# A change to a kernel

A Trainium2 kernel in Tile. Each change is traced through the code before it is run; then its result is given, and at the end why.

## The inputs

From the reference program:

~~~python
D_MODEL = 1024
BATCH = 1
SEQ = 512
DEPTH = 2
GRID_W = 64
CTX_LEN = 256
D_MIX = D_MODEL
CONV_W = D_MIX // 4
CONV_GROUPS = 4
CONV_K = 31
GLA_W = D_MIX // 4
GLA_HEADS = 4
GLA_DV = GLA_W // GLA_HEADS
GLA_DK = GLA_DV // 2
GLA_RANK = 16
GLA_GATE_NORM = 16.0
GLA_CHUNK = 64
ATT_W = D_MIX - CONV_W - GLA_W
HEAD_DIM = 64
N_HEADS = ATT_W // HEAD_DIM
N_KV_HEADS = 2
Q_BLOCK = 128
ROPE_BASE = 10000.0
ROT_FREQS = HEAD_DIM // 4
D_FF = 2816
N_MOD = 9
EPS = 1e-6
IN_SIZES = (CONV_W, CONV_W, GLA_HEADS * GLA_DK, GLA_HEADS * GLA_DK, GLA_W, GLA_W,
            GLA_RANK, GLA_RANK, ATT_W, N_KV_HEADS * HEAD_DIM, N_KV_HEADS * HEAD_DIM)
IN_WIDTH = sum(IN_SIZES)
kernel_name = "hymba_style_conv_gla_gqa_macaron_dit"
_drawn_inputs = setup_inputs
def setup_inputs(seed: int = 0) -> dict:
    key = jax.random.key(seed)
    ks = jax.random.split(key, 20)
    nrm = lambda k, shape, s: jax.random.normal(k, shape, jnp.float32) * s
    D = D_MODEL
    return {
        "x": nrm(ks[0], (BATCH, SEQ, D), 1.0),
        "c": nrm(ks[1], (BATCH, D), 1.0),
        "ctx": nrm(ks[2], (BATCH, CTX_LEN, D), 1.0),
        "c_ctx": nrm(ks[3], (D,), 1.0),
        "w_ada": nrm(ks[4], (DEPTH, D, N_MOD * D), 0.5 * D ** -0.5),
        "b_ada": nrm(ks[5], (DEPTH, N_MOD * D), 0.02),
        "g_norm": 1.0 + nrm(ks[6], (DEPTH, 3, D), 0.02),
        "w_ffn_in": nrm(ks[7], (DEPTH, 2, D, 2 * D_FF), D ** -0.5),
        "w_ffn_out": nrm(ks[8], (DEPTH, 2, D_FF, D), D_FF ** -0.5),
        "w_in": nrm(ks[9], (DEPTH, D, IN_WIDTH), D ** -0.5),
        "w_out": nrm(ks[10], (DEPTH, D_MIX, D), D_MIX ** -0.5),
        "w_dw": nrm(ks[11], (DEPTH, CONV_K, CONV_W), CONV_K ** -0.5),
        "b_dw": nrm(ks[12], (DEPTH, CONV_W), 0.02),
        "conv_norm_g": 1.0 + nrm(ks[13], (DEPTH, CONV_W), 0.02),
        "conv_norm_b": nrm(ks[14], (DEPTH, CONV_W), 0.02),
        "w_gla_gate": nrm(ks[15], (DEPTH, 2, GLA_RANK, GLA_HEADS * GLA_DK), GLA_RANK ** -0.5),
        "b_gla_gate": nrm(ks[16], (DEPTH, 2, GLA_HEADS * GLA_DK), 0.1),
        "gla_norm_g": 1.0 + nrm(ks[17], (DEPTH, GLA_HEADS, GLA_DV), 0.02),
        "q_norm_g": 1.0 + nrm(ks[18], (DEPTH, HEAD_DIM), 0.02),
        "k_norm_g": 1.0 + nrm(ks[19], (DEPTH, HEAD_DIM), 0.02),
    }
def setup_inputs(seed=0):
    import zlib
    import numpy as np
    out = dict(_drawn_inputs(seed))
    spreads = {}
    factors = {'ctx': 2.811,
     'g_norm': 6.318,
     'b_dw': 43.465,
     'conv_norm_g': 64.0,
     'conv_norm_b': 64.0,
     'b_gla_gate': 8.0,
     'gla_norm_g': 8.0,
     'q_norm_g': 8.0,
     'k_norm_g': 8.0}
    for name, (base, spread) in spreads.items():
        noise = np.random.default_rng([zlib.crc32(name.encode()), seed]).standard_normal(out[name].shape)
        drawn = base * np.exp(spread * noise) if base else spread * noise
        out[name] = __import__('jax').numpy.asarray(drawn.astype(out[name].dtype))
    for name, factor in factors.items():
        out[name] = (out[name] * factor).astype(out[name].dtype)
    return out
~~~

## The kernel

This version passes the check below. Parts that the changes do not touch are left out, as marked.

~~~python
import itertools
from contextlib import ExitStack
import concourse.bass as bass
import concourse.tile as tile
from concourse import mybir
from concourse._compat import with_exitstack
F32 = mybir.dt.float32
F32R = mybir.dt.float32r
I32 = mybir.dt.int32
AF = mybir.ActivationFunctionType
ALU = mybir.AluOpType
AX = mybir.AxisListType
PSUM = bass.MemoryType.PSUM
P = 128
D = 1024
KT = D // P
NX = 512
NCT = 256
T = NX + NCT
DEPTH = 2
FT = 22
N_MOD = 9
CONV_K = 31
EPS = 1e-6
TOKW = 416
O_BADA = 0
O_GN = 72
O_WDW = O_GN + 24
O_BDW = O_WDW + 62
O_CNG = O_BDW + 2
O_CNB = O_CNG + 2
O_GLG = O_CNB + 2
O_QN = O_GLG + 2
O_KN = O_QN + 1
O_WG = O_KN + 1
CSTW = O_WG + 256
G_ID = 0
G_CEN = 128
G_UF = 256
G_UB = 384
G_SF = 512
G_SB = 640
G_COS = 768
G_SIN = 1280
G_HM = 1792
G_SEL = 1796
G_ONE = 1798
GLBW = 1800
SEGX = (0, NX)
SEGC = (NX, NCT)
SLOTS = {"A": 8, "B": 6, "C": 4, "D": 2, "E": 5, "F": 3, "G": 4, "v": 1, "q": 2, "m": 2}
@with_exitstack
def backbone_kernel(ctx: ExitStack, tc: tile.TileContext, xT_d, cT_d, wada_d, w1_d, w2_d, wt_d, wk_d, wo_d,
                    cst_d, glb_d, out_d):
    nc = tc.nc
    const = ctx.enter_context(tc.tile_pool(name="const", bufs=1))
    wp = ctx.enter_context(tc.tile_pool(name="wp", bufs=1))
    hp = ctx.enter_context(tc.tile_pool(name="hp", bufs=8))
    sp = ctx.enter_context(tc.tile_pool(name="sp", bufs=1))
    sm = ctx.enter_context(tc.tile_pool(name="sm", bufs=4))
    big = ctx.enter_context(tc.tile_pool(name="big", bufs=2, space=PSUM))
    sml = ctx.enter_context(tc.tile_pool(name="sml", bufs=2, space=PSUM))
    park = ctx.enter_context(tc.tile_pool(name="park", bufs=1, space=bass.MemoryType.DRAM))
    glb = const.tile([P, GLBW], F32, name="glb")
    cst = [const.tile([P, CSTW], F32, name=f"cst{l}") for l in range(DEPTH)]
    mods = [const.tile([P, 2, N_MOD * KT], F32, name=f"mods{l}") for l in range(DEPTH)]
    gs = [const.tile([P, 2, 3 * KT], F32, name=f"gs{l}") for l in range(DEPTH)]
    spad = const.tile([P, KT, 32], F32, name="spad")
    cT = const.tile([P, KT, 2], F32, name="cT")
    ident = glb[:, G_ID:G_ID + P]
    ones = glb[:, G_ONE:G_ONE + 1]
    sel2 = glb[:, G_SEL:G_SEL + 2]
    uf = [glb[:, G_UF:G_UF + P], glb[:, G_UB:G_UB + P]]
    us = [glb[:, G_SF:G_SF + P], glb[:, G_SB:G_SB + P]]
    cen = glb[:, G_CEN:G_CEN + P]
    cos = glb[:, G_COS:G_COS + NX]
    sin = glb[:, G_SIN:G_SIN + NX]
    hm = glb[:, G_HM:G_HM + 4]
    def slot(tag, name, shape=(P, T), dt=F32):
        return sp.tile(list(shape), dt, tag=tag, name=name, bufs=SLOTS[tag])
    def bigt(name):
        return big.tile([P, 1024], F32, tag="big", name=name)
    def smlt(name, shape=(P, 512), tag="sml"):
        return sml.tile(list(shape), F32, tag=tag, name=name, bufs=2 if tag == "sml" else 1)
    def load_split(src, n=1024):
        r = wp.tile([P, 1024], F32, tag="raw", name="raw", bufs=2)
        nc.sync.dma_start(out=r[:, :n], in_=src)
        hi = wp.tile([P, 1024], F32R, tag="whi", name="whi", bufs=3)
        lo = wp.tile([P, 1024], F32R, tag="wlo", name="wlo", bufs=3)
        nc.scalar.copy(out=hi[:, :n], in_=r[:, :n])
        nc.vector.tensor_tensor(out=lo[:, :n], in0=r[:, :n], in1=hi[:, :n].bitcast(F32), op=ALU.subtract)
        return hi, lo
    def split(hi, lo, src):
        nc.scalar.copy(out=hi, in_=src)
        nc.vector.tensor_tensor(out=lo, in0=src, in1=hi.bitcast(F32), op=ALU.subtract)
    def rsqrt(v, n):
        y = sm.tile([P, 12], F32, tag="rsq_y", name="rsq_y")[:, :n]
        nv = sm.tile([P, 12], F32, tag="rsq_n", name="rsq_n")[:, :n]
        a = sm.tile([P, 12], F32, tag="rsq_a", name="rsq_a")[:, :n]
        nc.vector.tensor_scalar(out=y.bitcast(I32), in0=v.bitcast(I32), scalar1=1, scalar2=None,
                                op0=ALU.logical_shift_right)
        nc.vector.tensor_scalar(out=nv, in0=v, scalar1=-0.5, scalar2=None, op0=ALU.mult)
        nc.vector.tensor_scalar(out=y.bitcast(I32), in0=y.bitcast(I32), scalar1=-1.0,
                                scalar2=float(0x5F3759DF), op0=ALU.mult, op1=ALU.add)
        for _ in range(4):
            nc.vector.tensor_tensor(out=a, in0=y, in1=y, op=ALU.mult)
            nc.vector.tensor_tensor(out=a, in0=a, in1=nv, op=ALU.mult)
            nc.vector.scalar_tensor_tensor(out=y, in0=a, scalar=1.5, in1=y, op0=ALU.add, op1=ALU.mult)
        return y
    def ada(l, m0):
        ms = [m for m in (m0, m0 + 1) if m < N_MOD]
        nj = 2 * len(ms)
        ps = smlt("adaps", tag="ao")
        for k in range(KT):
            for j in range(nj):
                r = slot("G", "adaw", (P, 512))
                nc.sync.dma_start(out=r, in_=wada_d[l, ms[j // 2], k, :, (j % 2) * 512:(j % 2 + 1) * 512])
                nc.tensor.matmul(out=ps[32 * j:32 * j + 32, :], lhsT=spad[:, k, :], rhs=r, start=(k == 0),
                                 stop=(k == KT - 1))
            yield
        sb = slot("F", "adasb", (P, 512))
        nc.scalar.copy(out=sb[:32 * nj], in_=ps[:32 * nj])
        pt = smlt("adapt", (P, 4, P))
        for s in range(4):
            nc.tensor.transpose(out=pt[:, s, :32 * nj], in_=sb[:32 * nj, s * P:(s + 1) * P],
                                identity=ident[:32 * nj, :32 * nj])
        for v in range(2):
            dst = mods[l][:, v, m0 * KT:m0 * KT + 4 * nj]
            nc.vector.tensor_tensor(
                out=dst.rearrange("p (j s) -> p j s", s=4),
                in0=pt[:, :, v:32 * nj:32].rearrange("p s j -> p j s"),
                in1=cst[l][:, O_BADA + m0 * KT:O_BADA + m0 * KT + 4 * nj].rearrange("p (j s) -> p j s", s=4),
                op=ALU.add)
        for m in ms:
            for v in range(2):
                d = mods[l][:, v, m * KT:(m + 1) * KT]
                if m % 3 == 1:
                    nc.vector.scalar_tensor_tensor(
                        out=gs[l][:, v, (m // 3) * KT:(m // 3 + 1) * KT], in0=d, scalar=1.0,
                        in1=cst[l][:, O_GN + (m // 3) * KT:O_GN + (m // 3 + 1) * KT],
                        op0=ALU.add, op1=ALU.mult)
                elif m in (2, 8):
                    nc.vector.tensor_scalar(out=d, in0=d, scalar1=0.5, scalar2=None, op0=ALU.mult)
        yield
    def chain(*gens):
        for g in gens:
            yield from g
    def advance(gen, n=1):
        for _ in range(n):
            if next(gen, StopIteration) is StopIteration:
                return
    xt = [None] * KT
    class Norm:
        def __init__(self, l, j):
            self.l, self.j = l, j
            self.acc = slot("v", "acc")
            self.hh = self.hl = None
        def feed(self, seg, k):
            t0, n = seg
            if k == 0:
                nc.scalar.activation(out=self.acc[:, t0:t0 + n], in_=xt[k][:, t0:t0 + n], func=AF.Square)
                return
            s = slot("F", "sq")
            nc.scalar.activation(out=s[:, :n], in_=xt[k][:, t0:t0 + n], func=AF.Square)
            if k < KT - 1:
                nc.vector.tensor_tensor(out=self.acc[:, t0:t0 + n], in0=self.acc[:, t0:t0 + n], in1=s[:, :n],
                                        op=ALU.add)
            else:
                self.finish(seg, s)
        def finish(self, seg, s):
            l, j = self.l, self.j
            t0, n = seg
            v = 0 if t0 < NX else 1
            nt = n // P
            if self.hh is None:
                self.hh = [hp.tile([P, T], F32R, tag="hh", name=f"hh{k}") for k in range(KT)]
                self.hl = [hp.tile([P, T], F32R, tag="hl", name=f"hl{k}") for k in range(KT)]
            st = smlt("st")
            for t in range(nt):
                nc.tensor.matmul(out=st[:, t:t + 1], lhsT=self.acc[:, t0 + t * P:t0 + (t + 1) * P], rhs=ones,
                                 start=True, stop=False)
                nc.tensor.matmul(out=st[:, t:t + 1], lhsT=s[:, t * P:(t + 1) * P], rhs=ones,
                                 start=False, stop=True)
            var = sm.tile([P, 4], F32, tag="var", name="var")
            nc.vector.tensor_scalar(out=var[:, :nt], in0=st[:, :nt], scalar1=1.0 / D, scalar2=EPS,
                                    op0=ALU.mult, op1=ALU.add)
            r = rsqrt(var[:, :nt], nt)
            rb = smlt("rb")
            for t in range(nt):
                nc.tensor.transpose(out=rb[:, t * P:(t + 1) * P], in_=r[:, t:t + 1].to_broadcast([P, P]),
                                    identity=ident)
            for k in range(KT):
                a = slot("E", "nrm")
                nc.vector.tensor_tensor(out=a[:, :n], in0=xt[k][:, t0:t0 + n], in1=rb[:, :n], op=ALU.mult)
                nc.scalar.activation(out=a[:, :n], in_=a[:, :n], func=AF.Identity,
                                     scale=gs[l][:, v, j * KT + k:j * KT + k + 1],
                                     bias=mods[l][:, v, 3 * j * KT + k:3 * j * KT + k + 1])
                split(self.hh[k][:, t0:t0 + n], self.hl[k][:, t0:t0 + n], a[:, :n])
    def mm3(outs, w, m, segs, first, last):
        for o, (t0, n) in zip(outs, segs):
            nc.tensor.matmul(out=o, lhsT=w[0], rhs=m[0][:, t0:t0 + n], start=first, stop=False)
        for o, (t0, n) in zip(outs, segs):
            nc.tensor.matmul(out=o, lhsT=w[0], rhs=m[1][:, t0:t0 + n], start=False, stop=False)
        for o, (t0, n) in zip(outs, segs):
            nc.tensor.matmul(out=o, lhsT=w[1], rhs=m[0][:, t0:t0 + n], start=False, stop=last)
    def add_gated(l, mod, d, seg, o):
        t0, n = seg
        v = 0 if t0 < NX else 1
        x = xt[d][:, t0:t0 + n]
        nc.vector.scalar_tensor_tensor(out=x, in0=o[:, :n], scalar=mods[l][:, v, mod * KT + d:mod * KT + d + 1],
                                       in1=x, op0=ALU.mult, op1=ALU.add)
    def ffn(l, i, nm, segs, fill, per_up, first_up, after, ends):
        j = 2 * i
        hh, hl = nm.hh, nm.hl
        nt = sum(n for _, n in segs)
        def up(f):
            ps = []
            for t in (f, FT + f):
                whi, wlo = load_split(w1_d[l, i, t])
                p = bigt("up")
                ps.append(p)
                for k in range(KT):
                    ks = slice(k * P, (k + 1) * P)
                    mm3([p[:, t0:t0 + n] for t0, n in segs], (whi[:, ks], wlo[:, ks]), (hh[k], hl[k]), segs,
                        k == 0, k == KT - 1)
            a = slot("E", "sil")
            nc.scalar.activation(out=a[:, :nt], in_=ps[0][:, :nt], func=AF.Silu)
            nc.vector.tensor_tensor(out=a[:, :nt], in0=a[:, :nt], in1=ps[1][:, :nt], op=ALU.mult)
            gh = slot("B", "gh", dt=F32R)
            gl = slot("C", "gl", dt=F32R)
            split(gh[:, :nt], gl[:, :nt], a[:, :nt])
            return gh, gl
        def down_seg(w, g, d, seg):
            t0, n = seg
            o = smlt("dn", tag=("sml" if t0 == 0 else "pj"))
            ds = slice(d * P, (d + 1) * P)
            for q in range(len(w)):
                mm3([o[:, :n]], (w[q][0][:, ds], w[q][1][:, ds]), g[q], [seg], q == 0, q == len(w) - 1)
            add_gated(l, 3 * j + 2, d, seg, o)
        def down(c, g, tail):
            w = [load_split(w2_d[l, i, 2 * c + q]) for q in range(2)]
            if not tail:
                for d in range(KT):
                    for seg in segs:
                        down_seg(w, g, d, seg)
            else:
                for seg in ends:
                    for d in range(KT):
                        down_seg(w, g, d, seg)
                        after(seg, d)
        prev = None
        for c in range(FT // 2):
            g = []
            for q in range(2):
                g.append(up(2 * c + q))
                advance(fill, first_up if c == 0 else per_up)
            if prev is not None:
                down(c - 1, prev, False)
            prev = g
        down(FT // 2 - 1, prev, True)
    PJ = ("pj", "ao")
    SWAP = [(i + 16) % 32 for i in range(32)]
    def col(l, o):
        return cst[l][:, o:o + 1]
    def mix(l, nm, last, new_norm, ends):
        hh, hl = nm.hh, nm.hl
        own = [SEGX] if last else [SEGX, SEGC]
        both = [SEGX, SEGC]
        no = sum(n for _, n in own)
        nto = no // P
        def proj(m, segs, evac, step=KT, tags=PJ):
            whi, wlo = load_split(wt_d[l, m])
            for seg in segs:
                p = smlt("pj", tag=tags[next(flip) % len(tags)])
                for k in range(KT):
                    ks = slice(k * P, (k + 1) * P)
                    mm3([p[:, :seg[1]]], (whi[:, ks], wlo[:, ks]), (hh[k], hl[k]), [seg], k == 0, k == KT - 1)
                    if (k + 1) % step == 0 and k < KT - 1:
                        yield
                evac(p[:, :seg[1]], slice(seg[0], seg[0] + seg[1]))
                yield
        flip = itertools.count()
        def run(gen):
            for _ in gen:
                pass
        def stats(src, nt, st):
            st = st[:, :16].rearrange("p (t h) -> p t h", h=2)
            for t in range(nt):
                nc.tensor.matmul(out=st[:, t, :], lhsT=src[:, t * P:(t + 1) * P], rhs=sel2, start=True, stop=True)
            return st
        def inv_rms(st, nt):
            var = sm.tile([P, 12], F32, tag="var12", name="var12")
            nc.vector.tensor_scalar(out=var[:, :2 * nt], in0=st[:, :nt, :].rearrange("p t h -> p (t h)"),
                                    scalar1=1.0 / 64, scalar2=EPS, op0=ALU.mult, op1=ALU.add)
            return rsqrt(var[:, :2 * nt], 2 * nt)
        def spread(r, nt):
            rb = bigt("spread")
            w = slot("F", "rexp", (P, 12, 64))
            nc.scalar.copy(out=w[:, :2 * nt, :], in_=r.unsqueeze(2).to_broadcast([P, 2 * nt, 64]))
            wv = w.rearrange("p a b -> p (a b)")
            for t in range(nt):
                nc.tensor.transpose(out=rb[:, t * P:(t + 1) * P], in_=wv[:, t * P:(t + 1) * P], identity=ident)
            return rb
        pk = park.tile([P, KT, T], F32, name=f"park{l}", tag=f"park{l}")
# ... lines 305 to 308 left out
        gT = slot("C", "gT", (64, T))
        nc.gpsimd.memset(gT[32:64, :], 1.0)
        tb = [bigt("tok") for _ in range(2)]
        tp = [tb[t // 2][:, 512 * (t % 2):512 * (t % 2) + TOKW] for t in range(4)]
# ... lines 313 to 323 left out
        for t in range(6):
# ... lines 325 to 327 left out
            gk = sm.tile([P, 32], F32, tag="gk", name="gk")
# ... lines 329 to 332 left out
        def vtok(t):
            return vt[t // 3][:, t % 3, :]
# ... lines 335 to 343 left out
        def conv_in(c):
            sg = slot("E", "sg")
            cv.append(slot("E", "cacc"))
            def ev_gate(p, s, sg=sg):
                nc.scalar.activation(out=sg[:, s], in_=p, func=AF.Sigmoid)
            def ev_val(p, s, sg=sg, c=c):
                dst = hx[c][:, 15:15 + NX] if s.start == 0 else hc[:, c, 15:15 + NCT]
                nc.vector.tensor_tensor(out=dst, in0=sg[:, s], in1=p, op=ALU.mult)
            run(proj(2 + 2 + c, own, ev_gate))
            run(proj(2 + c, own, ev_val))
        conv_in(0)
        kT = slot("C", "kT")
        run(proj(1, both, lambda p, s: nc.scalar.copy(out=kT[:, s], in_=p)))
        qT = slot("C", "qT")
        run(proj(0, own, lambda p, s: nc.scalar.activation(out=qT[:, s], in_=p, func=AF.Copy, scale=32 ** -0.5)))
        conv_in(1)
        hi_pri = tc.high_priority(offset=1000)
        hi_pri.__enter__()
        la = [slot("B", f"la{i}", (P, 3, 256)) for i in range(2)]
# ... lines 363 to 373 left out
        def lat(t, d):
            return la[t // 3][:, t % 3, d * P:(d + 1) * P]
        kend = [slot("B", f"kend{i}", (P, 3, 2, P)) for i in range(2)]
        for i in range(2):
# ... lines 378 to 390 left out
        for d in range(2):
# ... lines 392 to 396 left out
            dc = sm.tile([P, 12], F32, tag=f"dec{d}", name=f"dec{d}", bufs=1)
# ... lines 398 to 430 left out
        oT = [slot("D", f"oT{a}") for a in range(2)]
# ... lines 432 to 461 left out
        hi_pri.__exit__(None, None, None)
        def rope(x, sh):
            nc.vector.stream_shuffle(out=sh[:, :NX], in_=x[:, :NX], mask=SWAP)
            nc.gpsimd.tensor_tensor(out=sh[:, :NX], in0=sh[:, :NX], in1=sin, op=ALU.mult)
            nc.gpsimd.tensor_tensor(out=x[:, :NX], in0=x[:, :NX], in1=cos, op=ALU.mult)
            nc.vector.tensor_tensor(out=x[:, :NX], in0=x[:, :NX], in1=sh[:, :NX], op=ALU.add)
        def pjt(name):
            return smlt(name, tag=PJ[next(flip) % 2])
        kx = slot("G", "kx")
        tmp = slot("G", "ktmp")
        def ev_k(p, s):
            nc.scalar.activation(out=kx[:, s], in_=p, func=AF.Copy, scale=col(l, O_KN))
            nc.scalar.activation(out=tmp[:, s], in_=p, func=AF.Square)
        run(proj(8, both, ev_k))
        r = inv_rms(stats(tmp, 6, pjt("kst")), 6)
        w = slot("G", "kexp", (P, 12, 64))
        nc.scalar.copy(out=w, in_=r.unsqueeze(2).to_broadcast([P, 12, 64]))
        wv = w.rearrange("p a b -> p (a b)")
        for t0, n in both:
            rb = pjt("krb")
            for t in range(n // P):
                nc.tensor.transpose(out=rb[:, t * P:(t + 1) * P], in_=wv[:, t0 + t * P:t0 + (t + 1) * P],
                                    identity=ident)
            nc.vector.tensor_tensor(out=kx[:, t0:t0 + n], in0=kx[:, t0:t0 + n], in1=rb[:, :n], op=ALU.mult)
        rope(kx, tmp)
        kh = slot("G", "kh", dt=F32R)
        kl = slot("G", "kl", dt=F32R)
        split(kh, kl, kx)
        K2 = []
        for e in range(2):
            pr = []
            for s in (kh, kl):
                t_ = slot("C", "kdup", dt=F32R)
                for g in range(2):
                    nc.gpsimd.dma_start(out=t_[64 * g:64 * g + 64, :], in_=s[64 * e:64 * e + 64, :])
                pr.append(t_)
            K2.append(pr)
        Q2, NRQ = {}, {}
        def queries(m):
            x = slot("G", "qx")
            tmp = slot("G", "qtmp")
            def ev_q(p, s):
                nc.scalar.activation(out=x[:, s], in_=p, func=AF.Copy, scale=col(l, O_QN))
                nc.scalar.activation(out=tmp[:, s], in_=p, func=AF.Square)
            run(proj(9 + m, own, ev_q))
            y = inv_rms(stats(tmp, nto, pjt("qst")), nto)
            r = sm.tile([P, 12], F32, tag=f"rq{m}", name=f"rq{m}", bufs=1)
            nc.vector.tensor_scalar(out=r[:, :2 * nto], in0=y, scalar1=-0.125, scalar2=None, op0=ALU.mult)
            NRQ[m] = r
            rope(x, tmp)
            qh = slot("G", "qh", dt=F32R)
            ql = slot("G", "ql", dt=F32R)
            split(qh[:, :no], ql[:, :no], x[:, :no])
            pr = []
            for e in range(2):
                t_ = slot("B", "qst2", dt=F32R)
                nc.gpsimd.dma_start(out=t_[0:64, :no], in_=qh[64 * e:64 * e + 64, :no])
                nc.gpsimd.dma_start(out=t_[64:128, :no], in_=ql[64 * e:64 * e + 64, :no])
                pr.append(t_)
            Q2[m] = pr
# ... lines 522 to 536 left out
        for a in range(2):
            s_ = slot("E", "sr")
            run(proj(6 + a, own, lambda p, s, s_=s_: nc.scalar.activation(out=s_[:, s], in_=p, func=AF.Silu)))
            sr.append(s_)
        mh = [hp.tile([P, T], F32R, tag="hh", name=f"mh{k}") for k in range(KT)]
        ml = [hp.tile([P, T], F32R, tag="hl", name=f"ml{k}") for k in range(KT)]
        for c in range(2):
            acc = cv[c]
            cp = bigt("cp")
            for t0, n in own:
# ... lines 547 to 564 left out
        pes, pts, sums, aos = {}, {}, {}, {}
        def keys(t):
            ks = both if t < 4 else [SEGC]
            return ks, ks[0][0], sum(n for _, n in ks)
        def scores(m, t, e):
            ks, k0, nk = keys(t)
            if (t, e) == (0, 0):
                sums[m] = sm.tile([P, 12], F32, tag="sums", name="sums", bufs=2)
                aos[m] = slot("D", "ao")
# ... lines 574 to 581 left out
            mn = sm.tile([P, 1], F32, tag="mn", name="mn")
# ... lines 583 to 643 left out
        def out_seg(w, d, seg):
            t0, n = seg
            o = smlt("op", tag=("sml" if t0 == 0 else "pj"))
            for k in range(KT):
                ks = slice(k * P, (k + 1) * P)
                mm3([o[:, :n]], (w[0][:, ks], w[1][:, ks]), (mh[k], ml[k]), [seg], k == 0, k == KT - 1)
            add_gated(l, 5, d, seg, o)
            nx.feed(seg, d)
# ... lines 652 to 657 left out
        for seg in ends:
            for i in range(hold):
                out_seg(ws[i], KT - hold + i, seg)
        return nx
    nc.sync.dma_start(out=cT, in_=cT_d)
    nc.vector.memset(spad, 0.0)
    nc.scalar.activation(out=spad[:, :, 0:2], in_=cT, func=AF.Silu)
    nc.sync.dma_start(out=glb, in_=glb_d)
    for l in range(DEPTH):
        nc.sync.dma_start(out=cst[l], in_=cst_d[l])
    first = ada(0, 0)
    advance(first, 4)
    for k in range(KT):
        xt[k] = slot("A", f"xt{k}")
        nc.sync.dma_start(out=xt[k], in_=xT_d[:, k, :])
    advance(first, 100)
    nm = Norm(0, 0)
    for seg in [SEGX, SEGC]:
        for k in range(KT):
            nm.feed(seg, k)
    HALF = [(0, 256), (256, 256)]
    for l in range(DEPTH):
        last = l == DEPTH - 1
        both = [SEGX, SEGC]
        nxt = Norm(l, 1)
        fill = chain(*[ada(0, m) for m in (2, 4, 6, 8)]) if l == 0 else iter(())
        ffn(l, 0, nm, both, fill, 2, 5, nxt.feed, both)
        advance(fill, 100)
        nm = mix(l, nxt, last, lambda: Norm(l, 2), HALF if last else both)
        if not last:
            nxt = Norm(l + 1, 0)
            fill = chain(*[ada(1, m) for m in (0, 2, 4, 6, 8)])
            ffn(l, 1, nm, both, fill, 2, 2, nxt.feed, both)
            advance(fill, 100)
            nm = nxt
        else:
            def store(seg, d):
                t0, n = seg
                nc.sync.dma_start(out=out_d[:, d, t0:t0 + n], in_=xt[d][:, t0:t0 + n])
            ffn(l, 1, nm, [SEGX], iter(()), 0, 0, store, [SEGX])
def _layout(inputs):
# ... lines 699 to 710 left out
    cols = np.concatenate(
        [ar(512, 768), ar(0, 512), ar(1024, 1280), ar(1824, 1952)]
        + [np.concatenate([1312 + 64 * m + ar(64), 1312 + 64 * (4 + m) + ar(64)]) for m in range(4)])
    wt = g["w_in"][:, :, cols]
    nm = len(cols) // P
    r["wt"] = f(wt.reshape(DEPTH, KT, P, nm, P).transpose(0, 3, 2, 1, 4).reshape(DEPTH, nm, P, D))
    cols = np.concatenate([ar(768, 1024), ar(1952, 2080), ar(1280, 1312)])
# ... lines 718 to 723 left out
    cst = np.zeros((DEPTH, P, CSTW), np.float32)
    for l in range(DEPTH):
# ... lines 726 to 731 left out
        c[:, O_QN] = np.tile(g["q_norm_g"][l], 2)
        c[:, O_KN] = np.tile(g["k_norm_g"][l], 2)
# ... lines 734 to 744 left out
    half = (i[:, None] // 64) == (i[None, :] // 64)
# ... lines 746 to 761 left out
def kernel(**inputs):
# ... lines 763 to 767 left out
    for name, a in _layout(inputs).items():
        arrays[f"in_{name}_dram"] = a
        args.append(nc.dram_tensor(f"in_{name}_dram", a.shape, mybir.dt.from_np(a.dtype), kind="ExternalInput").ap())
    args.append(nc.dram_tensor("out_0_dram", (P, KT, NX), F32, kind="ExternalOutput").ap())
# ... lines 772 to 777 left out
~~~

## The check

Each version is built for the chip and then run in the instruction-level simulator with its race detector on. The run must end, and the outputs must be finite and agree with the reference within bounds. A version can fail by a data race, a semaphore race, a deadlock, NaN or inf, wrong values, a read of memory that it has not written, or a refusal by the build. The simulator fills memory that was never written with NaN and refuses most reads of bytes that still belong to an earlier tile. Tile gives a tile its slot at its first write; tiles of one tag take their slots in the order in which the code first writes them, while other ready work may be reordered; a deadlock over slots is found when the kernel is built. The race detector takes semaphore waits and drains, with what follows from them, as order. Queue order serves between TensorE's matmuls and transposes, except in the row-tile case below; on another engine it does not order a compute instruction's write after an earlier compute instruction's read, whatever the distance. It also counts as data races, when nothing orders them, two engines on one PSUM bank and 32-partition quadrant, reads included; two matmuls from different row tiles of one tiling mode into one bank and quadrant; and two Pool instructions in which different Q7 cores both read or both write the same 16 partitions, the cores being counted from each operand's start partition. A wait on an engine's compute instruction covers its earlier compute instructions. Most reads of SBUF or PSUM bytes last written under another tensor's name are refused, padding included.

## Change 1, to the kernel above

~~~diff
--- before.py
+++ after.py
@@ -48,14 +48,14 @@
 GLBW = 1800
 SEGX = (0, NX)
 SEGC = (NX, NCT)
-SLOTS = {"A": 8, "B": 6, "C": 4, "D": 2, "E": 5, "F": 3, "G": 4, "v": 1, "q": 2, "m": 2}
+HW = T + 2
+SLOTS = {"a": 4, "b": 4, "c": 2, "d": 6, "A": 8, "E": 5, "F": 3, "v": 1, "q": 2, "m": 2}
 @with_exitstack
 def backbone_kernel(ctx: ExitStack, tc: tile.TileContext, xT_d, cT_d, wada_d, w1_d, w2_d, wt_d, wk_d, wo_d,
                     cst_d, glb_d, out_d):
     nc = tc.nc
     const = ctx.enter_context(tc.tile_pool(name="const", bufs=1))
     wp = ctx.enter_context(tc.tile_pool(name="wp", bufs=1))
-    hp = ctx.enter_context(tc.tile_pool(name="hp", bufs=8))
     sp = ctx.enter_context(tc.tile_pool(name="sp", bufs=1))
     sm = ctx.enter_context(tc.tile_pool(name="sm", bufs=4))
     big = ctx.enter_context(tc.tile_pool(name="big", bufs=2, space=PSUM))
@@ -65,8 +65,8 @@
     cst = [const.tile([P, CSTW], F32, name=f"cst{l}") for l in range(DEPTH)]
     mods = [const.tile([P, 2, N_MOD * KT], F32, name=f"mods{l}") for l in range(DEPTH)]
     gs = [const.tile([P, 2, 3 * KT], F32, name=f"gs{l}") for l in range(DEPTH)]
-    spad = const.tile([P, KT, 32], F32, name="spad")
-    cT = const.tile([P, KT, 2], F32, name="cT")
+    sc = const.tile([P, KT, 2], F32, name="sc")
+    one32 = const.tile([P, 32], F32, name="one32")
     ident = glb[:, G_ID:G_ID + P]
     ones = glb[:, G_ONE:G_ONE + 1]
     sel2 = glb[:, G_SEL:G_SEL + 2]
@@ -77,7 +77,11 @@
     sin = glb[:, G_SIN:G_SIN + NX]
     hm = glb[:, G_HM:G_HM + 4]
     def slot(tag, name, shape=(P, T), dt=F32):
-        return sp.tile(list(shape), dt, tag=tag, name=name, bufs=SLOTS[tag])
+        return sp.tile(list(shape), dt, tag=tag, name=name, bufs=SLOTS[tag[0]])
+    def htiles(g, name, n=T):
+        hh = [slot(("aaaacddd"[k]) + g, f"{name}h{k}", (P, n), F32R) for k in range(KT)]
+        hl = [slot(("bbbbcddd"[k]) + g, f"{name}l{k}", (P, n), F32R) for k in range(KT)]
+        return hh, hl
     def bigt(name):
         return big.tile([P, 1024], F32, tag="big", name=name)
     def smlt(name, shape=(P, 512), tag="sml"):
@@ -102,46 +106,76 @@
         nc.vector.tensor_scalar(out=nv, in0=v, scalar1=-0.5, scalar2=None, op0=ALU.mult)
         nc.vector.tensor_scalar(out=y.bitcast(I32), in0=y.bitcast(I32), scalar1=-1.0,
                                 scalar2=float(0x5F3759DF), op0=ALU.mult, op1=ALU.add)
-        for _ in range(4):
+        for _ in range(3):
             nc.vector.tensor_tensor(out=a, in0=y, in1=y, op=ALU.mult)
             nc.vector.tensor_tensor(out=a, in0=a, in1=nv, op=ALU.mult)
             nc.vector.scalar_tensor_tensor(out=y, in0=a, scalar=1.5, in1=y, op0=ALU.add, op1=ALU.mult)
         return y
-    def ada(l, m0):
-        ms = [m for m in (m0, m0 + 1) if m < N_MOD]
-        nj = 2 * len(ms)
-        ps = smlt("adaps", tag="ao")
-        for k in range(KT):
-            for j in range(nj):
-                r = slot("G", "adaw", (P, 512))
-                nc.sync.dma_start(out=r, in_=wada_d[l, ms[j // 2], k, :, (j % 2) * 512:(j % 2 + 1) * 512])
-                nc.tensor.matmul(out=ps[32 * j:32 * j + 32, :], lhsT=spad[:, k, :], rhs=r, start=(k == 0),
-                                 stop=(k == KT - 1))
-            yield
+    def ada_out(l, m, nv, ps, r0):
+        nr = 64 * nv
         sb = slot("F", "adasb", (P, 512))
-        nc.scalar.copy(out=sb[:32 * nj], in_=ps[:32 * nj])
+        nc.scalar.copy(out=sb[:nr], in_=ps[:nr])
         pt = smlt("adapt", (P, 4, P))
         for s in range(4):
-            nc.tensor.transpose(out=pt[:, s, :32 * nj], in_=sb[:32 * nj, s * P:(s + 1) * P],
-                                identity=ident[:32 * nj, :32 * nj])
-        for v in range(2):
-            dst = mods[l][:, v, m0 * KT:m0 * KT + 4 * nj]
+            nc.tensor.transpose(out=pt[:, s, :nr], in_=sb[:nr, s * P:(s + 1) * P], identity=ident[:nr, :nr])
+        for v in range(nv):
+            d = mods[l][:, v, m * KT:(m + 1) * KT]
+            c0, st = r0(v)
             nc.vector.tensor_tensor(
-                out=dst.rearrange("p (j s) -> p j s", s=4),
-                in0=pt[:, :, v:32 * nj:32].rearrange("p s j -> p j s"),
-                in1=cst[l][:, O_BADA + m0 * KT:O_BADA + m0 * KT + 4 * nj].rearrange("p (j s) -> p j s", s=4),
+                out=d.rearrange("p (j s) -> p j s", s=4),
+                in0=pt[:, :, c0:c0 + st + 1:st].rearrange("p s j -> p j s"),
+                in1=cst[l][:, O_BADA + m * KT:O_BADA + (m + 1) * KT].rearrange("p (j s) -> p j s", s=4),
                 op=ALU.add)
-        for m in ms:
-            for v in range(2):
-                d = mods[l][:, v, m * KT:(m + 1) * KT]
-                if m % 3 == 1:
-                    nc.vector.scalar_tensor_tensor(
-                        out=gs[l][:, v, (m // 3) * KT:(m // 3 + 1) * KT], in0=d, scalar=1.0,
-                        in1=cst[l][:, O_GN + (m // 3) * KT:O_GN + (m // 3 + 1) * KT],
-                        op0=ALU.add, op1=ALU.mult)
-                elif m in (2, 8):
-                    nc.vector.tensor_scalar(out=d, in0=d, scalar1=0.5, scalar2=None, op0=ALU.mult)
+            if m % 3 == 1:
+                nc.vector.scalar_tensor_tensor(
+                    out=gs[l][:, v, (m // 3) * KT:(m // 3 + 1) * KT], in0=d, scalar=1.0,
+                    in1=cst[l][:, O_GN + (m // 3) * KT:O_GN + (m // 3 + 1) * KT], op0=ALU.add, op1=ALU.mult)
+            elif m in (2, 8):
+                nc.vector.tensor_scalar(out=d, in0=d, scalar1=0.5, scalar2=None, op0=ALU.mult)
+    def ada(l, m, tags):
+        nv = 1 if l == DEPTH - 1 and m >= 5 else 2
+        ps = None
+        accs = []
+        for half in range(2):
+            acc = [slot("qm"[v], "adacc", (P, 512)) for v in range(nv)]
+            for k in range(KT):
+                r = slot(tags, "adaw", (P, 512))
+                nc.sync.dma_start(out=r, in_=wada_d[l, m, k, :, half * 512:(half + 1) * 512])
+                for v in range(nv):
+                    if k == 0:
+                        nc.vector.tensor_scalar(out=acc[v], in0=r, scalar1=sc[:, k, v:v + 1], scalar2=None,
+                                                op0=ALU.mult)
+                    else:
+                        nc.vector.scalar_tensor_tensor(out=acc[v], in0=r, scalar=sc[:, k, v:v + 1], in1=acc[v],
+                                                       op0=ALU.mult, op1=ALU.add)
+                if k < KT - 1:
+                    yield
+            accs.append(acc)
+            yield
+        ps = smlt("adaps", tag="ao")
+        for half in range(2):
+            for v in range(nv):
+                j = nv * half + v
+                nc.tensor.matmul(out=ps[32 * j:32 * j + 32, :], lhsT=one32, rhs=accs[half][v], start=True, stop=True)
+        ada_out(l, m, nv, ps, lambda v: (32 * v, 32 * nv))
         yield
+    def ada_first(l):
+        cT = slot("c2", "cT", (P, KT, 2))
+        nc.sync.dma_start(out=cT, in_=cT_d)
+        spad = slot("c2", "spad", (P, KT, 32))
+        nc.vector.memset(spad, 0.0)
+        nc.scalar.activation(out=sc, in_=cT, func=AF.Silu)
+        nc.vector.tensor_copy(out=spad[:, :, 0:2], in_=sc)
+        ps = [smlt("adaps", tag=g) for g in ("ao", "pj")]
+        tags = itertools.cycle(["a2"] * 4 + ["b2"] * 4 + ["d2"] * 6 + ["E"] * 5 + ["a1"] * 0)
+        for m in (1, 0):
+            for k in range(KT):
+                for half in range(2):
+                    r = slot(next(tags), "adaw", (P, 512))
+                    nc.sync.dma_start(out=r, in_=wada_d[l, m, k, :, half * 512:(half + 1) * 512])
+                    nc.tensor.matmul(out=ps[m][32 * half:32 * half + 32, :], lhsT=spad[:, k, :], rhs=r,
+                                     start=(k == 0), stop=(k == KT - 1))
+            ada_out(l, m, 2, ps[m], lambda v: (v, 32))
     def chain(*gens):
         for g in gens:
             yield from g
@@ -150,12 +184,10 @@
             if next(gen, StopIteration) is StopIteration:
                 return
     xt = [None] * KT
-    class Norm:
-        def __init__(self, l, j):
-            self.l, self.j = l, j
+    class Stats:
+        def __init__(self):
             self.acc = slot("v", "acc")
-            self.hh = self.hl = None
-        def feed(self, seg, k):
+        def square(self, seg, k):
             t0, n = seg
             if k == 0:
                 nc.scalar.activation(out=self.acc[:, t0:t0 + n], in_=xt[k][:, t0:t0 + n], func=AF.Square)
@@ -166,15 +198,11 @@
                 nc.vector.tensor_tensor(out=self.acc[:, t0:t0 + n], in0=self.acc[:, t0:t0 + n], in1=s[:, :n],
                                         op=ALU.add)
             else:
-                self.finish(seg, s)
-        def finish(self, seg, s):
-            l, j = self.l, self.j
+                self.last = s
+        def spread(self, seg):
             t0, n = seg
-            v = 0 if t0 < NX else 1
+            s = self.last
             nt = n // P
-            if self.hh is None:
-                self.hh = [hp.tile([P, T], F32R, tag="hh", name=f"hh{k}") for k in range(KT)]
-                self.hl = [hp.tile([P, T], F32R, tag="hl", name=f"hl{k}") for k in range(KT)]
             st = smlt("st")
             for t in range(nt):
                 nc.tensor.matmul(out=st[:, t:t + 1], lhsT=self.acc[:, t0 + t * P:t0 + (t + 1) * P], rhs=ones,
@@ -189,13 +217,56 @@
             for t in range(nt):
                 nc.tensor.transpose(out=rb[:, t * P:(t + 1) * P], in_=r[:, t:t + 1].to_broadcast([P, P]),
                                     identity=ident)
+            return rb
+    class Norm(Stats):
+        def __init__(self, l, j, g):
+            super().__init__()
+            self.l, self.j, self.g = l, j, g
+            self.hh = None
+        def feed(self, seg, k):
+            self.square(seg, k)
+            if k < KT - 1:
+                return
+            l, j = self.l, self.j
+            t0, n = seg
+            v = 0 if t0 < NX else 1
+            if self.hh is None:
+                self.hh, self.hl = htiles(self.g, "n")
+            rb = self.spread(seg)
             for k in range(KT):
                 a = slot("E", "nrm")
-                nc.vector.tensor_tensor(out=a[:, :n], in0=xt[k][:, t0:t0 + n], in1=rb[:, :n], op=ALU.mult)
-                nc.scalar.activation(out=a[:, :n], in_=a[:, :n], func=AF.Identity,
-                                     scale=gs[l][:, v, j * KT + k:j * KT + k + 1],
-                                     bias=mods[l][:, v, 3 * j * KT + k:3 * j * KT + k + 1])
-                split(self.hh[k][:, t0:t0 + n], self.hl[k][:, t0:t0 + n], a[:, :n])
+                hi, lo = self.hh[k][:, t0:t0 + n], self.hl[k][:, t0:t0 + n]
+                shift = mods[l][:, v, 3 * j * KT + k:3 * j * KT + k + 1]
+                nc.vector.scalar_tensor_tensor(out=a[:, :n], in0=xt[k][:, t0:t0 + n],
+                                               scalar=gs[l][:, v, j * KT + k:j * KT + k + 1], in1=rb[:, :n],
+                                               op0=ALU.mult, op1=ALU.mult)
+                nc.scalar.activation(out=hi, in_=a[:, :n], func=AF.Identity, bias=shift)
+                nc.vector.scalar_tensor_tensor(out=lo, in0=a[:, :n], scalar=shift, in1=hi.bitcast(F32), op0=ALU.add,
+                                               op1=ALU.subtract)
+    class Scale(Stats):
+        def __init__(self, l, j, g, nseg=2):
+            super().__init__()
+            self.l, self.j = l, j
+            o = "21"[int(g) - 1]
+            self.hh, self.hl = htiles(g, "s", HW)
+            for k in range(KT):
+                sh = mods[l][:, :, 3 * j * KT + k]
+                split(self.hh[k][:, NX:NX + 2], self.hl[k][:, NX:NX + 2], sh)
+            self.rb = slot("c" + o, "rb", (P, HW))
+            nc.vector.memset(self.rb[:, NX:NX + 2], 1.0)
+        def feed(self, seg, k):
+            l, j = self.l, self.j
+            t0, n = seg
+            v, c0 = (0, 0) if t0 < NX else (1, 2)
+            x, g = xt[k][:, t0:t0 + n], gs[l][:, v, j * KT + k:j * KT + k + 1]
+            hi, lo = self.hh[k][:, t0 + c0:t0 + c0 + n], self.hl[k][:, t0 + c0:t0 + c0 + n]
+            nc.scalar.activation(out=hi, in_=x, func=AF.Copy, scale=g)
+            nc.vector.scalar_tensor_tensor(out=lo, in0=x, scalar=g, in1=hi.bitcast(F32), op0=ALU.mult,
+                                           op1=ALU.subtract)
+            self.square(seg, k)
+            if k == KT - 1:
+                rb = self.spread(seg)
+                nc.scalar.copy(out=self.rb[:, t0 + c0:t0 + c0 + n], in_=rb[:, :n])
     def mm3(outs, w, m, segs, first, last):
         for o, (t0, n) in zip(outs, segs):
             nc.tensor.matmul(out=o, lhsT=w[0], rhs=m[0][:, t0:t0 + n], start=first, stop=False)
@@ -209,33 +280,44 @@
         x = xt[d][:, t0:t0 + n]
         nc.vector.scalar_tensor_tensor(out=x, in0=o[:, :n], scalar=mods[l][:, v, mod * KT + d:mod * KT + d + 1],
                                        in1=x, op0=ALU.mult, op1=ALU.add)
-    def ffn(l, i, nm, segs, fill, per_up, first_up, after, ends):
+    def ffn(l, i, nm, segs, g, fill, per_up, first_up, after, ends):
         j = 2 * i
-        hh, hl = nm.hh, nm.hl
-        nt = sum(n for _, n in segs)
+        hh, hl, rb = nm.hh, nm.hl, nm.rb
+        o = "21"[int(g) - 1]
+        nt = sum(n for _, n in segs) + 2
+        cols, p0 = ([(0, 386), (386, 384)], 126) if len(segs) == 2 else ([(0, 256), (256, 258)], 256)
         def up(f):
-            ps = []
+            uv = []
             for t in (f, FT + f):
                 whi, wlo = load_split(w1_d[l, i, t])
                 p = bigt("up")
-                ps.append(p)
                 for k in range(KT):
                     ks = slice(k * P, (k + 1) * P)
-                    mm3([p[:, t0:t0 + n] for t0, n in segs], (whi[:, ks], wlo[:, ks]), (hh[k], hl[k]), segs,
-                        k == 0, k == KT - 1)
-            a = slot("E", "sil")
-            nc.scalar.activation(out=a[:, :nt], in_=ps[0][:, :nt], func=AF.Silu)
-            nc.vector.tensor_tensor(out=a[:, :nt], in0=a[:, :nt], in1=ps[1][:, :nt], op=ALU.mult)
-            gh = slot("B", "gh", dt=F32R)
-            gl = slot("C", "gl", dt=F32R)
-            split(gh[:, :nt], gl[:, :nt], a[:, :nt])
+                    mm3([p[:, p0 + t0:p0 + t0 + n] for t0, n in cols], (whi[:, ks], wlo[:, ks]), (hh[k], hl[k]),
+                        cols, k == 0, k == KT - 1)
+                a = slot("E", "upv", (P, HW))
+                nc.vector.tensor_tensor(out=a[:, :nt], in0=p[:, p0:p0 + nt], in1=rb[:, :nt], op=ALU.mult)
+                if t == f:
+                    for v, (t0, n) in enumerate(segs):
+                        c = slice(t0 + 2 * v, t0 + 2 * v + n)
+                        nc.scalar.activation(out=a[:, c], in_=a[:, c], func=AF.Silu, bias=a[:, NX + v:NX + v + 1])
+                uv.append(a)
+            sil, u = uv
+            for v, (t0, n) in enumerate(segs):
+                c = slice(t0 + 2 * v, t0 + 2 * v + n)
+                nc.vector.scalar_tensor_tensor(out=sil[:, c], in0=u[:, c], scalar=u[:, NX + v:NX + v + 1],
+                                               in1=sil[:, c], op0=ALU.add, op1=ALU.mult)
+            gh = slot("a" + o, "gh", (P, HW), F32R)
+            gl = slot("b" + o, "gl", (P, HW), F32R)
+            split(gh[:, :nt], gl[:, :nt], sil[:, :nt])
             return gh, gl
         def down_seg(w, g, d, seg):
             t0, n = seg
             o = smlt("dn", tag=("sml" if t0 == 0 else "pj"))
             ds = slice(d * P, (d + 1) * P)
             for q in range(len(w)):
-                mm3([o[:, :n]], (w[q][0][:, ds], w[q][1][:, ds]), g[q], [seg], q == 0, q == len(w) - 1)
+                mm3([o[:, :n]], (w[q][0][:, ds], w[q][1][:, ds]), g[q], [(t0 if t0 < NX else t0 + 2, n)], q == 0,
+                    q == len(w) - 1)
             add_gated(l, 3 * j + 2, d, seg, o)
         def down(c, g, tail):
             w = [load_split(w2_d[l, i, 2 * c + q]) for q in range(2)]
@@ -262,8 +344,10 @@
     SWAP = [(i + 16) % 32 for i in range(32)]
     def col(l, o):
         return cst[l][:, o:o + 1]
-    def mix(l, nm, last, new_norm, ends):
+    def mix(l, nm, last, gr, new_norm, ends):
         hh, hl = nm.hh, nm.hl
+        o_ = "21"[int(gr) - 1]
+        gB, gC, gG, gD = "d" + o_, "a" + o_, "b" + o_, "c" + o_
         own = [SEGX] if last else [SEGX, SEGC]
         both = [SEGX, SEGC]
         no = sum(n for _, n in own)
@@ -306,7 +390,7 @@
             nc.sync.dma_start(out=pk[:, k, :no], in_=xt[k][:, :no])
         vt = [slot("A", f"vt{i}", (P, 3, 256)) for i in range(2)]
         av = slot("v", "av", (P, 6, P))
-        gT = slot("C", "gT", (64, T))
+        gT = slot(gC, "gT", (64, T))
         nc.gpsimd.memset(gT[32:64, :], 1.0)
         tb = [bigt("tok") for _ in range(2)]
         tp = [tb[t // 2][:, 512 * (t % 2):512 * (t % 2) + TOKW] for t in range(4)]
@@ -352,14 +436,14 @@
             run(proj(2 + 2 + c, own, ev_gate))
             run(proj(2 + c, own, ev_val))
         conv_in(0)
-        kT = slot("C", "kT")
+        kT = slot(gC, "kT")
         run(proj(1, both, lambda p, s: nc.scalar.copy(out=kT[:, s], in_=p)))
-        qT = slot("C", "qT")
+        qT = slot(gC, "qT")
         run(proj(0, own, lambda p, s: nc.scalar.activation(out=qT[:, s], in_=p, func=AF.Copy, scale=32 ** -0.5)))
         conv_in(1)
         hi_pri = tc.high_priority(offset=1000)
         hi_pri.__enter__()
-        la = [slot("B", f"la{i}", (P, 3, 256)) for i in range(2)]
+        la = [slot(gB, f"la{i}", (P, 3, 256)) for i in range(2)]
         for i in range(2):
             z = bigt("z")
             for t in range(3):
@@ -373,7 +457,7 @@
             nc.vector.scalar_tensor_tensor(out=lv, in0=z[:, :T], scalar=0.0, in1=u, op0=ALU.min, op1=ALU.subtract)
         def lat(t, d):
             return la[t // 3][:, t % 3, d * P:(d + 1) * P]
-        kend = [slot("B", f"kend{i}", (P, 3, 2, P)) for i in range(2)]
+        kend = [slot(gB, f"kend{i}", (P, 3, 2, P)) for i in range(2)]
         for i in range(2):
             ep = bigt("ep")
             for t in range(3):
@@ -428,7 +512,7 @@
         attm = [slot("m", f"attm{d}", (P, 4, P)) for d in range(2)]
         for d in range(2):
             nc.gpsimd.memset(attm[d], 0.0)
-        oT = [slot("D", f"oT{a}") for a in range(2)]
+        oT = [slot(gD, f"oT{a}") for a in range(2)]
         for t in range(nto):
             ap_ = bigt("ap").rearrange("p (d h i) -> p d h i", d=2, h=4)
             qb = []
@@ -467,14 +551,14 @@
             nc.vector.tensor_tensor(out=x[:, :NX], in0=x[:, :NX], in1=sh[:, :NX], op=ALU.add)
         def pjt(name):
             return smlt(name, tag=PJ[next(flip) % 2])
-        kx = slot("G", "kx")
-        tmp = slot("G", "ktmp")
+        kx = slot(gG, "kx")
+        tmp = slot(gG, "ktmp")
         def ev_k(p, s):
             nc.scalar.activation(out=kx[:, s], in_=p, func=AF.Copy, scale=col(l, O_KN))
             nc.scalar.activation(out=tmp[:, s], in_=p, func=AF.Square)
         run(proj(8, both, ev_k))
         r = inv_rms(stats(tmp, 6, pjt("kst")), 6)
-        w = slot("G", "kexp", (P, 12, 64))
+        w = slot(gG, "kexp", (P, 12, 64))
         nc.scalar.copy(out=w, in_=r.unsqueeze(2).to_broadcast([P, 12, 64]))
         wv = w.rearrange("p a b -> p (a b)")
         for t0, n in both:
@@ -484,22 +568,22 @@
                                     identity=ident)
             nc.vector.tensor_tensor(out=kx[:, t0:t0 + n], in0=kx[:, t0:t0 + n], in1=rb[:, :n], op=ALU.mult)
         rope(kx, tmp)
-        kh = slot("G", "kh", dt=F32R)
-        kl = slot("G", "kl", dt=F32R)
+        kh = slot(gG, "kh", dt=F32R)
+        kl = slot(gG, "kl", dt=F32R)
         split(kh, kl, kx)
         K2 = []
         for e in range(2):
             pr = []
             for s in (kh, kl):
-                t_ = slot("C", "kdup", dt=F32R)
+                t_ = slot(gC, "kdup", dt=F32R)
                 for g in range(2):
                     nc.gpsimd.dma_start(out=t_[64 * g:64 * g + 64, :], in_=s[64 * e:64 * e + 64, :])
                 pr.append(t_)
             K2.append(pr)
         Q2, NRQ = {}, {}
         def queries(m):
-            x = slot("G", "qx")
-            tmp = slot("G", "qtmp")
+            x = slot(gG, "qx")
+            tmp = slot(gG, "qtmp")
             def ev_q(p, s):
                 nc.scalar.activation(out=x[:, s], in_=p, func=AF.Copy, scale=col(l, O_QN))
                 nc.scalar.activation(out=tmp[:, s], in_=p, func=AF.Square)
@@ -509,12 +593,12 @@
             nc.vector.tensor_scalar(out=r[:, :2 * nto], in0=y, scalar1=-0.125, scalar2=None, op0=ALU.mult)
             NRQ[m] = r
             rope(x, tmp)
-            qh = slot("G", "qh", dt=F32R)
-            ql = slot("G", "ql", dt=F32R)
+            qh = slot(gG, "qh", dt=F32R)
+            ql = slot(gG, "ql", dt=F32R)
             split(qh[:, :no], ql[:, :no], x[:, :no])
             pr = []
             for e in range(2):
-                t_ = slot("B", "qst2", dt=F32R)
+                t_ = slot(gB, "qst2", dt=F32R)
                 nc.gpsimd.dma_start(out=t_[0:64, :no], in_=qh[64 * e:64 * e + 64, :no])
                 nc.gpsimd.dma_start(out=t_[64:128, :no], in_=ql[64 * e:64 * e + 64, :no])
                 pr.append(t_)
@@ -538,8 +622,7 @@
             s_ = slot("E", "sr")
             run(proj(6 + a, own, lambda p, s, s_=s_: nc.scalar.activation(out=s_[:, s], in_=p, func=AF.Silu)))
             sr.append(s_)
-        mh = [hp.tile([P, T], F32R, tag="hh", name=f"mh{k}") for k in range(KT)]
-        ml = [hp.tile([P, T], F32R, tag="hl", name=f"ml{k}") for k in range(KT)]
+        mh, ml = htiles(gr, "m")
         for c in range(2):
             acc = cv[c]
             cp = bigt("cp")
@@ -570,7 +653,7 @@
             ks, k0, nk = keys(t)
             if (t, e) == (0, 0):
                 sums[m] = sm.tile([P, 12], F32, tag="sums", name="sums", bufs=2)
-                aos[m] = slot("D", "ao")
+                aos[m] = slot(gD, "ao")
             s = bigt("s")
             lhs = Q2[m][e][:, t * P:(t + 1) * P]
             for i in range(2):
@@ -659,42 +742,46 @@
             for i in range(hold):
                 out_seg(ws[i], KT - hold + i, seg)
         return nx
-    nc.sync.dma_start(out=cT, in_=cT_d)
-    nc.vector.memset(spad, 0.0)
-    nc.scalar.activation(out=spad[:, :, 0:2], in_=cT, func=AF.Silu)
     nc.sync.dma_start(out=glb, in_=glb_d)
     for l in range(DEPTH):
         nc.sync.dma_start(out=cst[l], in_=cst_d[l])
-    first = ada(0, 0)
-    advance(first, 4)
+    nc.vector.memset(one32, 1.0)
+    ada_first(0)
     for k in range(KT):
         xt[k] = slot("A", f"xt{k}")
         nc.sync.dma_start(out=xt[k], in_=xT_d[:, k, :])
-    advance(first, 100)
-    nm = Norm(0, 0)
+    nm = Scale(0, 0, "1")
     for seg in [SEGX, SEGC]:
         for k in range(KT):
             nm.feed(seg, k)
-    HALF = [(0, 256), (256, 256)]
+    both = [SEGX, SEGC]
+    half = [(0, 256), (256, 256)]
+    g = "1"
     for l in range(DEPTH):
         last = l == DEPTH - 1
-        both = [SEGX, SEGC]
-        nxt = Norm(l, 1)
-        fill = chain(*[ada(0, m) for m in (2, 4, 6, 8)]) if l == 0 else iter(())
-        ffn(l, 0, nm, both, fill, 2, 5, nxt.feed, both)
-        advance(fill, 100)
-        nm = mix(l, nxt, last, lambda: Norm(l, 2), HALF if last else both)
+        o = "21"[int(g) - 1]
+        nxt = Norm(l, 1, g)
+        todo = range(2, N_MOD) if l == 0 else (5, 6, 7, 8)
+        fill = chain(*[ada(l, m, "d" + o) for m in todo])
+        ffn(l, 0, nm, both, g, fill, 6 if l == 0 else 4, 9 if l == 0 else 4, nxt.feed, both)
+        advance(fill, 1000)
+        nm = mix(l, nxt, last, g, lambda: Scale(l, 2, o), half if last else both)
+        g, o = o, g
         if not last:
-            nxt = Norm(l + 1, 0)
-            fill = chain(*[ada(1, m) for m in (0, 2, 4, 6, 8)])
-            ffn(l, 1, nm, both, fill, 2, 2, nxt.feed, both)
-            advance(fill, 100)
-            nm = nxt
+            fill = chain(*[ada(1, m, "d" + o) for m in range(5)])
+            lazy = []
+            def after(seg, d):
+                if not lazy:
+                    advance(fill, 1000)
+                    lazy.append(Scale(l + 1, 0, g))
+                lazy[0].feed(seg, d)
+            ffn(l, 1, nm, both, g, fill, 4, 4, after, both)
+            nm = lazy[0]
         else:
             def store(seg, d):
                 t0, n = seg
                 nc.sync.dma_start(out=out_d[:, d, t0:t0 + n], in_=xt[d][:, t0:t0 + n])
-            ffn(l, 1, nm, [SEGX], iter(()), 0, 0, store, [SEGX])
+            ffn(l, 1, nm, [SEGX], g, iter(()), 0, 0, store, [SEGX])
 def _layout(inputs):
     import numpy as np
     f = np.ascontiguousarray
~~~

### Trace

1. Hunks in order.
- `SLOTS`: tags a:4, b:4, c:2, d:6, each in groups "1" and "2"; `HW = 770`; pool `hp` removed.
- `spad`/`cT` leave `const`; new `sc`, `one32`.
- `slot` takes `bufs` from `tag[0]`; `htiles` puts hh in a,a,a,a,c,d,d,d and hl in b,b,b,b,c,d,d,d.
- `rsqrt`: 3 Newton steps.
- `ada_out`: copies `ps[:64*nv]` to `sb` (F), transposes into `adapt`, writes `mods`, `gs`.
- `ada`: VectorE accumulation in tags q/m, ones-matmul into PSUM "ao".
- `ada_first`: `cT`, `spad` in c2; PSUM "ao" and "pj"; weights cycle a2, b2, d2, E.
- `Stats`/`Norm`/`Scale`: `Scale` writes hh/hl of width 770 and `rb` in "c"+o.
- `ffn`: matmul columns shifted by `p0`; `upv` (E), `gh`/`gl` in "a"+o, "b"+o.
- `mix`: B, C, G, D renamed to the other group's d, a, b, c; `mh, ml = htiles(gr)`.
- Main loop: group alternation, new `fill` counts, lazy `Scale`.

2. SBUF space per partition. Wide tags a, b, c, d in both groups: 32 slots; E: 5. A 770-wide fp32 row is 3080 B; 32-byte alignment is assumed here, giving 3104 B. 37 × 3104 = 114848. A, F, v: 12 × 3072 = 36864. `wp`: 8 × 4096 = 32768. q and m: 4 slots of at least 2048 = 8192; other q tiles lie in omitted lines. `const`: glb 7200, cst 2 × 424 × 4 = 3392, mods 1152, gs 384, sc 64, one32 128 = 12320. Sum 204992 B plus `sm`. The Trainium skill, "SBUF — State Buffer", gives about 208 KiB usable, 212992 B. Against the old version: 33 slots (hp 16, B, C, D, G 16... corrected: hp 16 + B 6 + C 4 + D 2 + G 4 = 32) become 32, so growth is 37 × 32 = 1184 B, less 1088 B of `spad`/`cT`, plus 192 B. Net growth is about 300 B; the exact total cannot be formed, since the q and `sm` tiles are partly omitted.

3. `ada_first`, what is written to PSUM. `ps[0]` is tag "ao", `ps[1]` is tag "pj", each (128, 512). The matmul writes `ps[m][32 * half:32 * half + 32, :]` with `half in range(2)`. m=1, k=0: partitions 0–31, then 32–63. k=4 and k=7: the same two ranges. `lhsT=spad[:, k, :]` has 32 columns, so each output spans 32 partitions. Both groups lie in different quadrants of one bank, so their `start` flags do not disturb each other; the Trainium skill, "PSUM — Partial Sum Buffer", says a first matmul clears bits only on the quadrants it writes. After k=7 partitions 64–127 of `ps[1]` have no writer.

4. `ada_first`, what is read. The call is `ada_out(l, m, 2, ps[m], lambda v: (v, 32))`, so `nv = 2` and `nr = 64 * nv = 128`. The first instruction is `nc.scalar.copy(out=sb[:nr], in_=ps[:nr])`: all 128 partitions × 512 columns of `ps[1]`. Does anything write partitions 64–127 of this tile under its name first? `spad` has a memset, `ps` has none; `ada_first(0)` is the first user of PSUM in the program, with only DMAs and the `one32` memset before it. The old code copied `ps[:32 * nj]`, matching exactly the nj quadrants written. Here two quadrants are written and four are read. The later selection `pt[:, :, c0:c0 + st + 1:st]` with (v, 32) takes only columns v and v+32, so the unwritten half never reaches `mods`; the read itself, however, covers 64 × 2048 B never written. The same happens for m=0 on the "ao" tile. This is a read of unwritten memory on every schedule.

5. Does anything fail earlier, at build? Slots in `ada_first`: 32 weight tiles over a cycle of 19 (4 a2, 4 b2, 6 d2, 5 E). Tile 20 reuses a2 after its matmul, which needs only `spad`. c2 holds `cT` and `spad`, 2 of 2; `rb` of `Scale(0, 0, "1")` takes c2 after `cT` is read by the Silu. That closes. PSUM: big 2 × 2 banks, sml 2, ao 1, pj 1 = 8 banks, with tile shapes as declared by `bigt`/`smlt`.

6. `ada` reads. nv=2: j = 2·half + v runs 0..3, all four quadrants written, `nr = 128`. `r0(v) = (32v, 64)`: v=1 picks columns 32 and 96, i.e. half 0 and half 1 of v=1. nv=1: j = 0, 1, `nr = 64`, columns 0 and 32. Both match. Tags q and m hold two `adacc` each (one per half), equal to their 2 slots; the next m waits for the matmul written before it. All four matmuls have K=128, so they are column tiles of one row tile.

7. `ffn` columns. Two segments: outputs `p[:, 126:512]` (386) and `p[:, 512:896]` (384), each inside a bank; `nt = 770`, read `p[:, 126:896]`, all written. One segment: 256:512 and 512:770, `nt = 514`. hh columns 512:514 come from `split` in `Scale.__init__`, context tokens at 514:770, `rb[:, 512:514] = 1.0`. In the last ffn `half` feeds 0:512, so 0:514 is covered. Algebra: W·(x·gs)·r + W·shift, with the shift product in column NX+v, outside the slices 0:512 and 514:770 that Silu overwrites. `down_seg` skips the two columns with `t0 + 2`. `sil[:, 512:514]` was written by the multiply, so `split` over `:nt` reads written bytes.

8. Order of `mods` against its readers. ada yields 17 times. Layer 0, first ffn: before `down(0)`, four advances, 9+9+6+6 = 30 ≥ 17, so m=2 is traced before `add_gated` reads it. Total 18 + 20×6 = 138 ≥ 7×17 = 119, so m=3, 4 precede the tail `Norm.feed`. Layer 1: 88 ≥ 68; mods 0–4 come from the previous ffn, flushed by `advance(fill, 1000)`. With nv=1 for m ≥ 5 in layer 1, `Scale(1, 2)` reads `mods[l][:, :, 3 * j * KT + k]` for both v at m=6, but `mods[1][:, 1, 48:56]` has no writer. This is a second unwritten read, late in the run.

9. Slot cycles later on. In the tail of ffn, `Norm(l, 1, g)` takes group g after the last `up` has released the `Scale` tiles; `gh`/`gl` need 4 live (prev and current), equal to a:4, b:4. In `mix`, `mh` in group gr waits for the projections that read hh, and `Scale(l, 2, o)` waits for K2, Q2 and `ao` in group o. Tag v has one slot shared by `acc` and `av`; `Stats.__init__` only declares `acc`, first written at `square`. The position of `new_norm()` and the remaining projections lie in omitted lines of `mix`, so a cycle there cannot be traced; the printed lines show none.

10. Remaining operands. `scalar_tensor_tensor` in `Norm.feed` has one PSUM input (`rb`); `upv` has one (`p`). Two pointer-free SBUF inputs elsewhere start at partition 0. `rsqrt`: initial error about 3.5% goes to 2e-3, 5e-6, then fp32 level after three steps. Removed instructions carried no hand-written waits; Tile derives them.

11. Weighing. No build refusal or deadlock follows from the printed lines, though space is tight and `mix` is partly omitted. The first certain fault is the ScalarE copy in `ada_out` from `ada_first`, reading PSUM partitions 64–127 that no matmul wrote (step 4). The `mods[1][:, 1, 48:56]` read (step 8) follows; should either pass as NaN, the selected columns keep most of it from the output. The forecast is a failure by a read of unwritten memory.

Verdict before the run: it reads memory that it has not written, or goes out of bounds (chance of passing: 6 in 100).

### Result

The version read memory that it had not written, or went out of bounds.

~~~text
RuntimeError: Attempt to read data for psum tensor adaps_95 (id: 2) accessed memory that's partially uninitialized
~~~

## Trying a fix

Step 4 found this: `adaps_95` is a PSUM tile of `ada_first`, whose two halves fill 64 partitions while `nr` is 128. A repair can pass the written row count. Step 8 names the same slip at `mods[1][:, 1, 48:56]`, so those pad columns need a finite value.

~~~diff
--- before.py
+++ after.py
@@ -112,6 +112,5 @@
             nc.vector.scalar_tensor_tensor(out=y, in0=a, scalar=1.5, in1=y, op0=ALU.add, op1=ALU.mult)
         return y
-    def ada_out(l, m, nv, ps, r0):
-        nr = 64 * nv
+    def ada_out(l, m, nv, ps, r0, nr):
         sb = slot("F", "adasb", (P, 512))
         nc.scalar.copy(out=sb[:nr], in_=ps[:nr])
@@ -158,5 +157,5 @@
                 j = nv * half + v
                 nc.tensor.matmul(out=ps[32 * j:32 * j + 32, :], lhsT=one32, rhs=accs[half][v], start=True, stop=True)
-        ada_out(l, m, nv, ps, lambda v: (32 * v, 32 * nv))
+        ada_out(l, m, nv, ps, lambda v: (32 * v, 32 * nv), 64 * nv)
         yield
     def ada_first(l):
@@ -176,5 +175,5 @@
                     nc.tensor.matmul(out=ps[m][32 * half:32 * half + 32, :], lhsT=spad[:, k, :], rhs=r,
                                      start=(k == 0), stop=(k == KT - 1))
-            ada_out(l, m, 2, ps[m], lambda v: (v, 32))
+            ada_out(l, m, 2, ps[m], lambda v: (v, 32), 64)
     def chain(*gens):
         for g in gens:
@@ -747,4 +746,5 @@
         nc.sync.dma_start(out=cst[l], in_=cst_d[l])
     nc.vector.memset(one32, 1.0)
+    nc.vector.memset(mods[DEPTH - 1][:, 1, 6 * KT:7 * KT], 0.0)
     ada_first(0)
     for k in range(KT):
~~~

The copy and transposes in `ada_first` now cover 64 rows, and the selected columns 0, 32, 1 and 33 lie within them. `ada` keeps 128 or 64 rows. The memset makes column 513 of the last `Scale` zero, and `down_seg` never reads that column. No tile is added. The remaining risk is a later fault: `rb` in `Scale` waits for `mh4` and `ml4` in a two-slot tag, and part of `mix` is left out. A pass is more likely than not. Chance of passing: 77 in 100.

The patched version passed the check.

The pass confirms that the 64-row copy and transposes close the reported read, and that the build and check accept the slot use, including `rb` behind `mh4` and `ml4`. It is a cure: only written rows are read, and no order is added. It gives up nothing of the change except one small memset. The memset's value reaches no output, since the last `ffn` has `[SEGX]` alone, so `v` is 0 only and neither the bias and scalar at column `NX + v` in `up` nor `down_seg` uses column 513, so that part only makes the read defined. It was not tested alone, so the run does not prove it was needed, and the patched version was not run on a chip.

## Why change 1 failed

The rule comes from the check: most reads, this ScalarE copy's among them, may cover only bytes already written, whichever columns are selected afterwards. Before the change the copy's bound and the number of quadrants written both came from `nj`, and both values of v were computed for every m, so `mods` had no gap.

Chip (not run): the Trainium skill, "PSUM — Partial Sum Buffer", says that within a process PSUM keeps what the previous kernel left. Finite leftovers would land only in unselected columns 64–127 of `pt`. Whether a leftover NaN or inf would spread through the 128-row transpose is left open here.

The trace in hindsight. Steps 4 and 8 hold. Step 4 decided the run. Its remark that "the unwritten half never reaches `mods`" holds for finite leftovers; for NaN through the transpose it is unsettled, and so is step 11's remark that the selected columns would keep most of a NaN from the output, as far as it concerns the copy. Step 8's second unwritten read was not reached in the failing run; the code supports it, and the patched version fills exactly those columns, so no run showed it alone. Step 2 rested on an assumed 32-byte alignment and on omitted tiles, and step 9 on omitted lines of `mix`. The failing run reached the simulator, so the build had accepted the space and the slot cycles, and the patched version ran to the end.

To carry over. When one evacuation helper serves two matmul layouts, count for each caller the PSUM partitions written and compare them with the range the helper copies; a size derived from one caller's layout can overshoot the other's. When a change skips work for some indices, look for readers that still take all of them.
